# Normalised layer with state-space and gated recurrent branches, merged by gates

A Trainium2 kernel in Tile, and a series of changes to it. Each change is traced through the code, then its result is given.

The kernel handles 2048 tokens in two halves of 1024, each in two blocks of 512, and keeps the normalised input as high and low parts so that three matmuls give nearly fp32 products. Python generators emit the work: `weave` interleaves dense projections with side work such as `hgrn_core`, `hgrn_fin`, `ssm_build` and `ssm`, and then runs both generators to their end. The Tensor engine keeps the emitted order under `tc.manual_schedule`, while ready work on the other engines may move. On-chip tiles rotate by tag: eight `y` slots, twelve `s` slots, two `ev` slots, two slots for each `hp` tag, and four PSUM pools. Intermediates such as `u_d`, `y_d`, `sg_d` and the state-space tables pass through DRAM tiles, and tracked reads and writes of each tile order the engines.

## The inputs

The reference program's inputs, by name, type and shape:

~~~text
x: float32 [1, 2048, 1024]
norm_w: float32 [1, 1024]
w_in: float32 [1, 1024, 5632]
ssm_lambda_re: float32 [1, 32, 64]
ssm_lambda_im: float32 [1, 32, 64]
ssm_b_re: float32 [1, 32, 64, 16]
ssm_b_im: float32 [1, 32, 64, 16]
ssm_c_re: float32 [1, 32, 16, 64]
ssm_c_im: float32 [1, 32, 16, 64]
ssm_d: float32 [1, 32, 16]
ssm_log_dt: float32 [1, 32]
ssm_w_glu: float32 [1, 512, 512]
ssm_b_glu: float32 [1, 512]
hgrn_lb_logits: float32 [2, 512]
hgrn_norm_w: float32 [1, 512]
w_proj_a: float32 [1, 512, 1024]
w_proj_b: float32 [1, 512, 1024]
w_out: float32 [1, 1024, 1024]
final_norm_w: float32 [1024]
~~~

## The kernel

This version passes the check below. Parts that the changes do not touch are left out, as marked.

~~~python
import math
from contextlib import ExitStack
import numpy as np
import concourse.bass as bass
import concourse.tile as tile
from concourse import mybir
from concourse._compat import with_exitstack
from concourse.masks import make_identity
F32 = mybir.dt.float32
F32R = mybir.dt.float32r
I32 = mybir.dt.int32
U8 = mybir.dt.uint8
AF = mybir.ActivationFunctionType
ALU = mybir.AluOpType
PSUM = bass.MemoryType.PSUM
DRAM = bass.MemoryType.DRAM
L = 2048
D = 1024
HALF = 1024
NBLK = 2
G = 32
EPS = 1e-6
SL_U, SL_QF, SL_VO, SL_ZB, SL_ZA, SL_GA, SL_GB = 0, 2, 6, 10, 12, 14, 18
# ... lines 24 to 48 left out
):
    nc = tc.nc
    V = nc.vector
    S = nc.scalar
    P = nc.gpsimd
    mm = nc.tensor.matmul
    const = ctx.enter_context(tc.tile_pool(name="const", bufs=1))
    rp = ctx.enter_context(tc.tile_pool(name="rp", bufs=32))
    wpool = ctx.enter_context(tc.tile_pool(name="wpool", bufs=3))
    yp = ctx.enter_context(tc.tile_pool(name="yp", bufs=8))
    sp = ctx.enter_context(tc.tile_pool(name="sp", bufs=12))
    hp = ctx.enter_context(tc.tile_pool(name="hp", bufs=2))
    psd = ctx.enter_context(tc.tile_pool(name="psd", bufs=4, space=PSUM))
    psc = ctx.enter_context(tc.tile_pool(name="psc", bufs=2, space=PSUM))
    psm = ctx.enter_context(tc.tile_pool(name="psm", bufs=1, space=PSUM))
    pss = ctx.enter_context(tc.tile_pool(name="pss", bufs=1, space=PSUM))
    dram = ctx.enter_context(tc.tile_pool(name="dram", bufs=1, space=DRAM))
    w_d = dram.tile([128, G, 128], F32, name="w_d")
    v_d = dram.tile([128, G, 128], F32, name="v_d")
    m_d = dram.tile([128, G, 128], F32, name="m_d")
    e_d = dram.tile([128, G, 48], F32, name="e_d")
    u_d = [dram.tile([512, 8, 128], F32, name=f"u_d{a}") for a in range(2)]
    y_d = [[dram.tile([128, 4, 128], F32, name=f"y_d{a}_{b}") for b in range(8)] for a in range(2)]
    sg_d = [[dram.tile([128, HALF], F32, name=f"sg_d{a}_{j}") for j in range(16)] for a in range(2)]
    def s2(name):
        return sp.tile([128, 512], F32, name=name, tag="s")
    def y4(name):
        return yp.tile([128, 1024], F32, name=name, tag="y")
    def h2(name, tag):
        return hp.tile([128, 512], F32, name=name, tag=tag)
    def split(raw, hi, lo):
        S.activation(hi, raw, AF.Copy)
        V.tensor_tensor(lo, raw, hi.bitcast(F32), op=ALU.subtract)
    ident = const.tile([128, 128], F32, name="ident")
    make_identity(nc, ident)
    ones = const.tile([128, 128], F32, name="ones")
    P.memset(ones, 1.0)
    masks = const.tile([128, 6, 128], U8, name="masks")
    nw_t = const.tile([128, 8], F32, name="nw_t")
    bg_t = const.tile([128, 4], F32, name="bg_t")
    lb_t = const.tile([128, 2, 4], F32, name="lb_t")
    hnw_t = const.tile([128, 4], F32, name="hnw_t")
    d_t = const.tile([16, G], F32, name="d_t")
    r8 = const.tile([128, G], F32, name="r8")
    h0 = const.tile([128, G], F32, name="h0")
    lbp = const.tile([128, 2, 4], F32, name="lbp")
    carry = const.tile([128, 4, 128], F32, name="carry")
    s_buf = [const.tile([128, 4, 128], F32, name=f"s_buf{i}") for i in range(2)]
    small = const.tile([128, 256], F32, name="small")
    smi = const.tile([128, 64], I32, name="smi")
    nc.sync.dma_start(nw_t, nw)
    cnt = [0]
    def newton_rsqrt(ssq, n, inv_n, y):
        k = cnt[0] % 4
        cnt[0] += 1
        v = small[:, k * 32 : k * 32 + n]
        t = small[:, k * 32 + 16 : k * 32 + 16 + n]
        i = smi[:, k * 16 : k * 16 + n]
        V.tensor_scalar(v, ssq, inv_n, EPS, op0=ALU.mult, op1=ALU.add)
        V.tensor_scalar(i, v.bitcast(I32), 1, None, op0=ALU.logical_shift_right)
        V.tensor_scalar(y.bitcast(I32), i, -1.0, float(0x5F3759DF), op0=ALU.mult, op1=ALU.add)
        for _ in range(3):
            V.tensor_tensor(t, y, y, op=ALU.mult)
            V.scalar_tensor_tensor(t, t, -0.5, v, op0=ALU.mult, op1=ALU.mult)
            V.scalar_tensor_tensor(y, t, 1.5, y, op0=ALU.add, op1=ALU.mult)
    def exp32(x, e, t, ti):
        xc, k, r, p = t
        V.tensor_scalar(xc, x, -87.0, 88.0, op0=ALU.max, op1=ALU.min)
        V.tensor_scalar(k, xc, 1.0 / math.log(2.0), 12582912.0, op0=ALU.mult, op1=ALU.add)
        V.tensor_scalar(k, k, -12582912.0, None, op0=ALU.add)
# ... lines 119 to 126 left out
    XH = [[[None] * NBLK for _ in range(8)] for _ in range(2)]
    XL = [[[None] * NBLK for _ in range(8)] for _ in range(2)]
    rst = const.tile([128, 16], F32, name="rst")
    ssx = const.tile([128, 16], F32, name="ssx")
    def norm_stats(a, b):
        t0 = a * HALF + b * 512
        c0 = a * 8 + b * 4
        for i in range(4):
            if a == 0:
                xr = y4(f"xr{a}{b}{i}")
            else:
                xr = wpool.tile([128, 1024], F32, name=f"xr{a}{b}{i}", tag="wr", bufs=2)
            nc.sync.dma_start(xr, xn[t0 + i * 128 : t0 + (i + 1) * 128, :])
            S.activation(xr, xr, AF.Square, accum_out=ssx[:, c0 + i : c0 + i + 1])
        newton_rsqrt(ssx[:, c0 : c0 + 4], 4, 1.0 / D, rst[:, c0 : c0 + 4])
        dg = s2(f"dg{a}{b}")
        for i in range(4):
            V.tensor_scalar(dg[:, i * 128 : (i + 1) * 128], ident, rst[:, c0 + i : c0 + i + 1], None, op0=ALU.mult)
        return dg
    def norm_apply(a, b, dg):
        t0 = a * HALF + b * 512
        ps = pss.tile([128, 512], F32, name=f"psn{a}{b}", tag="pss")
# ... lines 149 to 151 left out
        for k in range(8):
            xr = s2(f"xtr{a}{b}{k}")
            nc.sync.dma_start(xr, xt[k, :, t0 : t0 + 512])
            V.scalar_tensor_tensor(xr, xr, nw_t[:, k : k + 1], rb, op0=ALU.mult, op1=ALU.mult)
            xh = rp.tile([128, 512], F32R, name=f"xh{a}{b}{k}", tag="r")
            xl = rp.tile([128, 512], F32R, name=f"xl{a}{b}{k}", tag="r")
            if a == 0 and b == 0 and k % 2 == 1:
                S.activation(xh, xr, AF.Copy)
                P.tensor_tensor(xl, xr, xh.bitcast(F32), op=ALU.subtract)
            else:
                split(xr, xh, xl)
            XH[a][k][b] = xh
            XL[a][k][b] = xl
    def load_w(src, shape, name):
        n = shape[1] * shape[2]
        raw = wpool.tile(shape, F32, name="r" + name, tag="wr", bufs=2)
        nc.sync.dma_start(raw, src)
        hi = wpool.tile(shape, F32R, name="h" + name, tag="wh")
        lo = wpool.tile(shape, F32R, name="l" + name, tag="wl")
        split(raw, hi, lo)
        return hi, lo
    def proj_feat(a, sl, evac, blks=(0, 1)):
        ps = {}
        for kh in range(2):
            hi, lo = load_w(wi[sl, kh], [128, 4, 256], f"w{a}_{sl}_{kh}{blks[0]}")
            for ft in range(2):
                for b in blks:
                    if kh == 0:
                        ps[ft, b] = psd.tile([128, 512], F32, name=f"pd{a}_{sl}_{ft}{b}", tag="psd")
                    o = ps[ft, b]
                    for k in range(4):
                        kk = kh * 4 + k
                        wh = hi[:, k, ft * 128 : (ft + 1) * 128]
                        wl = lo[:, k, ft * 128 : (ft + 1) * 128]
                        mm(o, wh, XH[a][kk][b], start=(kk == 0), stop=False)
                        mm(o, wh, XL[a][kk][b], start=False, stop=False)
                        mm(o, wl, XH[a][kk][b], start=False, stop=(kk == 7))
                    if kh == 1:
                        evac(ft, b, o)
                    yield
    def proj_tok(a, sl, evac):
        w = [load_w(wi[sl, kh], [128, 4, 256], f"w{a}_{sl}_{kh}") for kh in range(2)]
        for b in range(NBLK):
            ps = [None] * 4
            for kh in range(2):
                hi, lo = w[kh]
                for c in range(4):
                    if kh == 0:
                        ps[c] = psd.tile([128, 256], F32, name=f"pt{a}_{sl}_{b}{c}", tag="psd")
                    o = ps[c]
                    for k in range(4):
                        kk = kh * 4 + k
                        xh = XH[a][kk][b][:, c * 128 : (c + 1) * 128]
                        xl = XL[a][kk][b][:, c * 128 : (c + 1) * 128]
                        mm(o, xh, hi[:, k, :], start=(kk == 0), stop=False)
                        mm(o, xh, lo[:, k, :], start=False, stop=False)
                        mm(o, xl, hi[:, k, :], start=False, stop=(kk == 7))
                    if kh == 1:
                        evac(b, c, o)
                    if c % 2 == 1:
                        yield
    def proj_u(a):
        ut = {}
        for b in range(NBLK):
            for i in range(2):
                def evac(ft, b, ps, i=i):
                    f = i * 2 + ft
                    if b == 0:
                        ut[f] = yp.tile([128, 8, 128], F32, name=f"ut{a}{f}", tag="y")
                    S.activation(
                        ut[f][:, :, b * 64 : (b + 1) * 64], ps.rearrange("p (c s) -> p s c", s=8), AF.Copy
                    )
                    if b == 1:
                        nc.sync.dma_start(u_d[a][f * 128 : f * 128 + 128], ut[f])
                yield from proj_feat(a, SL_U + i, evac, (b,))
    def cmul_small(dst_re, dst_im, ar, ai, br, bi, t0, t1, eng):
        eng.tensor_tensor(t0, ar, br, op=ALU.mult)
        eng.tensor_tensor(t1, ai, bi, op=ALU.mult)
        eng.tensor_tensor(dst_re, t0, t1, op=ALU.subtract)
        eng.tensor_tensor(t0, ar, bi, op=ALU.mult)
        eng.tensor_tensor(t1, ai, br, op=ALU.mult)
        eng.tensor_tensor(dst_im, t0, t1, op=ALU.add)
    def small_params():
# ... lines 235 to 244 left out
        mx = small[:, 128:132]
        V.tensor_tensor(mx, lb_t[:, 0, :], lb_t[:, 1, :], op=ALU.max)
        df = small[:, 136:144].rearrange("p (a b) -> p a b", a=2)
        V.tensor_tensor(df, lb_t, mx.unsqueeze(1).to_broadcast([128, 2, 4]), op=ALU.subtract)
# ... lines 249 to 259 left out
    def ssm_build():
        A1 = sp.tile([128, 16, G], F32, name="A1", tag="s")
        A2 = sp.tile([128, 16, G], F32, name="A2", tag="s")
        col = [A1[:, i, :] for i in range(16)] + [A2[:, i, :] for i in range(16)]
        lr, li, dt, em, ar1, ai1, nr, cfr, cfi, den, q0, q1, q2, q3, e8 = col[:15]
        ti = smi[:, 16:48]
        for hh in range(2):
# ... lines 267 to 269 left out
        X1, X2, T1, T2 = [sp.tile([128, G, 16], F32, name=n, tag="s") for n in ("X1", "X2", "T1", "T2")]
# ... lines 271 to 324 left out
        s0, k0 = sn3[:, 0, :], cs3[:, 0, :]
        V.tensor_scalar(q1, em, 1.0, None, op0=ALU.add)
        V.tensor_tensor(ar1, q1, k0, op=ALU.mult)
        V.tensor_tensor(ai1, q1, s0, op=ALU.mult)
        V.tensor_tensor(nr, em, k0, op=ALU.mult)
        V.tensor_tensor(nr, nr, cm0, op=ALU.add)
# ... lines 331 to 342 left out
        AR = sp.tile([128, G, 16], F32, name="AR", tag="s")
        AI = sp.tile([128, G, 16], F32, name="AI", tag="s")
# ... lines 345 to 349 left out
        n = 1
        while n < 8:
            ta = tw[:, 0 : G * n].rearrange("p (g j) -> p g j", j=n)
            tb = tw[:, 512 : 512 + G * n].rearrange("p (g j) -> p g j", j=n)
# ... lines 354 to 364 left out
        EL = yp.tile([128, 2, G, 16], F32, name="EL", tag="y")
        EH = sp.tile([128, 2, G, 8], F32, name="EH", tag="s")
        for E, base, nn in ((EL, 1, 16), (EH, 5, 8)):
# ... lines 368 to 370 left out
            j = base
            while n < nn:
                ta = tw[:, 0 : G * n].rearrange("p (g j) -> p g j", j=n)
                tb = tw[:, 512 : 512 + G * n].rearrange("p (g j) -> p g j", j=n)
# ... lines 375 to 389 left out
        BB = sp.tile([128, G, 16], F32, name="BB", tag="s")
        BS = sp.tile([128, G, 16], F32, name="BS", tag="s")
# ... lines 392 to 400 left out
        P.tensor_tensor(BS, BS, t3, op=ALU.subtract)
        yield
        zt = s2("zt")
        P.memset(zt, 0.0)
# ... lines 405 to 410 left out
        for q in range(4):
            gs = slice(q * 8, q * 8 + 8)
            W = yp.tile([128, 8, 8, 16], F32, name=f"W{q}", tag="y")
            C = yp.tile([128, 8, 8, 16], F32, name=f"C{q}", tag="y")
            Tm = yp.tile([128, 8, 8, 16], F32, name=f"Tm{q}", tag="y")
            sh4 = [128, 8, 8, 16]
            pw = lambda A, lo: A[:, gs, lo : lo + 8].unsqueeze(3).to_broadcast(sh4)
            bv = lambda B: B[:, gs, :].unsqueeze(2).to_broadcast(sh4)
            P.tensor_tensor(C, pw(AR, 0), bv(T1), op=ALU.mult)
# ... lines 420 to 422 left out
            Tw = yp.tile([128, 8, 8, 16], F32, name=f"Tw{q}", tag="y")
            V.tensor_tensor(W, pw(AR, 8), bv(BB), op=ALU.mult)
            V.tensor_tensor(Tw, pw(AI, 8), bv(BS), op=ALU.mult)
            V.tensor_tensor(W, W, Tw, op=ALU.add)
            KT = yp.tile([16, 8, 128], F32, name=f"KT{q}", tag="y")
            WT = yp.tile([128, 8, 128], F32, name=f"WT{q}", tag="y")
            yield
            for half in range(2):
                ps = pss.tile([128, 4, 128], F32, name=f"psw{q}{half}", tag="pss")
                for j in range(4):
                    g = half * 4 + j
                    nc.tensor.transpose(ps[:, j, :], W[:, g].rearrange("p s q -> p (s q)"), ident)
                S.activation(WT[:, half * 4 : half * 4 + 4, :], ps, AF.Copy)
                ps = pss.tile([16, 4, 128], F32, name=f"psk{q}{half}", tag="pss")
                for j in range(4):
                    g = half * 4 + j
                    mm(ps[:, j, 0:16], BB[:, q * 8 + g, :], T1[:, q * 8 + g, :], start=True, stop=True)
                    mm(ps[:, j, 16:128], BB[:, q * 8 + g, :], C[:, g, 0:7, :].rearrange("p t q -> p (t q)"),
                       start=True, stop=True)
                S.activation(KT[:, half * 4 : half * 4 + 4, :], ps, AF.Copy)
            nc.sync.dma_start(w_d[:, gs, :], WT)
            dd = sp.tile([16, 8, 16], F32, name=f"dd{q}", tag="s")
            sh = [16, 8, 16]
            P.tensor_tensor(dd, ident[0:16, 0:16].unsqueeze(1).to_broadcast(sh),
                            d_t[:, gs].unsqueeze(2).to_broadcast(sh), op=ALU.mult)
            P.tensor_tensor(KT[:, :, 0:16], KT[:, :, 0:16], dd, op=ALU.add)
            for s in range(8):
                nc.sync.dma_start(m_d[s * 16 : s * 16 + 16, gs, 16 * s : 128], KT[:, :, 0 : 128 - 16 * s])
    def ssm_tabs(a, b):
        gs = slice(b * 4, b * 4 + 4)
        E = sp.tile([128, 4, 48], F32, name=f"E{a}{b}", tag="s")
        nc.sync.dma_start(E, e_d[:, gs, :])
        CC = sp.tile([128, 4, 8, 16], F32, name=f"CC{a}{b}", tag="s")
        SS = sp.tile([128, 4, 8, 16], F32, name=f"SS{a}{b}", tag="s")
        T = sp.tile([128, 4, 8, 16], F32, name=f"T{a}{b}", tag="s")
        sh = [128, 4, 8, 16]
        lr_ = E[:, :, 0:16].unsqueeze(2).to_broadcast(sh)
        li_ = E[:, :, 16:32].unsqueeze(2).to_broadcast(sh)
        hr_ = E[:, :, 32:40].unsqueeze(3).to_broadcast(sh)
        hi_ = E[:, :, 40:48].unsqueeze(3).to_broadcast(sh)
        P.tensor_tensor(CC, lr_, hr_, op=ALU.mult)
        P.tensor_tensor(T, li_, hi_, op=ALU.mult)
        P.tensor_tensor(CC, CC, T, op=ALU.subtract)
        V.tensor_tensor(SS, lr_, hi_, op=ALU.mult)
        T_ = sp.tile([128, 4, 8, 16], F32, name=f"T_{a}{b}", tag="s")
        V.tensor_tensor(T_, li_, hr_, op=ALU.mult)
        V.tensor_tensor(SS, SS, T_, op=ALU.add)
        U = yp.tile([128, 2, 4, 128], F32, name=f"UW{a}{b}", tag="y")
        VM = yp.tile([128, 2, 4, 128], F32, name=f"VM{a}{b}", tag="y")
        src = u_d[a][b * 64 : b * 64 + 64].rearrange("(g p) s c -> s p g c", p=16)
        for s in range(8):
            nc.sync.dma_start(U[s * 16 : s * 16 + 16, 0], src[s])
        nc.sync.dma_start(U[:, 1], w_d[:, gs, :])
        nc.sync.dma_start(VM[:, 0], v_d[:, gs, :])
        nc.sync.dma_start(VM[:, 1], m_d[:, gs, :])
        return CC, SS, T, T_, U[:, 0], U[:, 1], VM[:, 0], VM[:, 1]
    def ssm_batch(a, b, tabs):
        gs = slice(b * 4, b * 4 + 4)
        CC, SS, T, T_, U, Wt, Vt, Mt = tabs
        C2 = CC.rearrange("p g a b -> p g (a b)")
        S2 = SS.rearrange("p g a b -> p g (a b)")
        ps = pss.tile([128, 4, 128], F32, name=f"psg{a}{b}", tag="pss")
        for j in range(4):
            mm(ps[:, j, :], Wt[:, j, :], U[:, j, :], start=True, stop=True)
        t1 = T.rearrange("p g a b -> p g (a b)")
        t2 = T_.rearrange("p g a b -> p g (a b)")
        V.tensor_tensor(t1, ps, C2, op=ALU.mult)
        V.tensor_tensor(t2[0:64], ps[64:128], S2[64:128], op=ALU.mult)
        V.tensor_tensor(t2[64:128], ps[0:64], S2[0:64], op=ALU.mult)
        V.tensor_tensor(t1, t1, t2, op=ALU.add)
        if a == 0:
            p0 = None
        else:
            p0 = small[:, 192 + (b % 2) * 16 : 196 + (b % 2) * 16]
            p1 = small[:, 200 + (b % 2) * 16 : 204 + (b % 2) * 16]
# ... lines 498 to 502 left out
        for j in range(4):
            g = b * 4 + j
            V.tensor_tensor_scan(
                t2[:, j, :], r8[:, g : g + 1].to_broadcast([128, 128]), t1[:, j, :],
                0.0 if a == 0 else p0[:, j : j + 1], op0=ALU.mult, op1=ALU.add,
            )
        V.tensor_tensor(t1, t2, C2, op=ALU.mult)
        t3 = sp.tile([128, 4, 128], F32, name=f"t3{a}{b}", tag="s")
# ... lines 511 to 513 left out
        if a == 0:
            P.memset(Hs[:, :, 0:1], 0.0)
        else:
            P.tensor_copy(Hs[:, :, 0], hv)
        V.tensor_tensor(Hs[:, :, 1:128], t1[:, :, 0:127], t3[:, :, 0:127], op=ALU.subtract)
        if a == 0:
            V.tensor_tensor(h0[:, gs], t1[:, :, 127], t3[:, :, 127], op=ALU.subtract)
        yield
        py = pss.tile([128, 4, 128], F32, name=f"psy{a}{b}", tag="pss")
        for j in range(4):
            mm(py[:, j, :], Mt[:, j, :], U[:, j, :], start=True, stop=False)
            mm(py[:, j, :], Vt[:, j, :], Hs[:, j, :], start=False, stop=True)
        Yt = t1
        S.activation(Yt, py, AF.Copy)
        nc.sync.dma_start(y_d[a][b], Yt)
        yield
    def ssm(a, q0, q1):
        tabs = ssm_tabs(a, q0)
        prev = None
        for q in range(q0, q1):
            g = ssm_batch(a, q, tabs)
            next(g)
            yield
            if prev is not None:
                next(prev)
                yield
            if q + 1 < q1:
                tabs = ssm_tabs(a, q + 1)
            prev = g
        yield
        next(prev)
        yield
    YA = [[None] * 4 for _ in range(2)]
    YB = [[None] * 4 for _ in range(2)]
    def zb_pair(a, i):
        def evac(ft, b, ps):
            h = i * 2 + ft
            if b == 0:
                YB[a][h] = y4(f"yb{a}{h}")
            y = YB[a][h][:, b * 512 : (b + 1) * 512]
            S.activation(y, ps, AF.Sigmoid)
            V.scalar_tensor_tensor(y, ps, hnw_t[:, h : h + 1], y, op0=ALU.mult, op1=ALU.mult)
        yield from proj_feat(a, SL_ZB + i, evac)
    st_prev = [None]
    HT = {}
    def head_proj(a, h):
        Ft = [h2(f"F{a}{h}{b}", "F") for b in range(NBLK)]
        Qt = [h2(f"Q{a}{h}{b}", "Q") for b in range(NBLK)]
        def evac(ft, b, ps):
            if ft == 0:
                S.activation(Qt[b], ps, AF.Sigmoid)
                V.tensor_tensor(Qt[b], Qt[b], ps, op=ALU.mult)
            else:
                S.activation(Ft[b], ps, AF.Sigmoid)
                V.tensor_scalar(Ft[b], Ft[b], lbp[:, 1, h : h + 1], lbp[:, 0, h : h + 1], op0=ALU.mult, op1=ALU.add)
        yield from proj_feat(a, SL_QF + h, evac)
        Vt = [h2(f"V{a}{h}{b}", "V") for b in range(NBLK)]
        Og = [h2(f"O{a}{h}{b}", "O") for b in range(NBLK)]
        def evac2(b, c, ps):
            S.activation(Vt[b][:, c * 128 : (c + 1) * 128], ps[:, 0:128], AF.Copy)
            S.activation(Og[b][:, c * 128 : (c + 1) * 128], ps[:, 128:256], AF.Sigmoid)
        HT[a, h] = (Ft, Qt, Vt, Og)
        yield from proj_tok(a, SL_VO + h, evac2)
    ssq = const.tile([128, 16], F32, name="ssq")
    rso = const.tile([128, 16], F32, name="rso")
    OO = {}
    def ch(t, c):
        return t[:, c * 128 : (c + 1) * 128]
    def hgrn_block(a, h, b):
# ... lines 583 to 585 left out
        K = h2("K" + n, "K")
# ... lines 587 to 592 left out
        for lv in range(9):
            if lv <= 7:
                ps = psc.tile([128, 4, 128], F32, name=f"sc{n}_{lv}", tag="psc")
# ... lines 596 to 611 left out
            else:
                ps = psm.tile([128, 512], F32, name=f"pk{n}", tag="psm")
                for c in range(4):
                    nc.tensor.transpose(ch(ps, c), ch(K, c), ident)
                KT = h2("KT" + n, "x")
# ... lines 617 to 620 left out
            elif lv <= 7:
# ... lines 622 to 632 left out
                m *= 2
            yield
        ps = psm.tile([128, 512], F32, name=f"pv{n}", tag="psm")
        for c in range(4):
            mm(ch(ps, c), ch(KT, c), ch(Vv, c), start=True, stop=True)
        st = h2("st" + n, "st")
        pv = None if (a == 0 and b == 0) else (carry[:, h, :] if b == 0 else st_prev[0])
        prevs = []
        for c in range(4):
            prevs.append(pv)
            if pv is None:
                V.tensor_copy(ch(st, c), ch(ps, c))
            else:
                V.scalar_tensor_tensor(ch(st, c), pv, tot[:, c : c + 1], ch(ps, c), op0=ALU.mult, op1=ALU.add)
            pv = ch(st, c)
        st_prev[0] = pv
        if a == 0 and b == NBLK - 1:
            P.tensor_copy(carry[:, h, :], pv)
        yield
        ps = psm.tile([128, 512], F32, name=f"po{n}", tag="psm")
        for c in range(4):
            mm(ch(ps, c), Sb[:, c, :], ch(Vv, c), start=True, stop=(prevs[c] is None))
            if prevs[c] is not None:
                mm(ch(ps, c), ch(Q, c), prevs[c], start=False, stop=True)
        oo = h2("oo" + n, "oo")
# ... lines 658 to 660 left out
        for c in range(4):
            i = o8 + b * 4 + c
            S.activation(ch(jk, c), ch(oo, c), AF.Square, accum_out=ssq[:, i : i + 1])
        yield
    def hgrn_core(a, h):
        o8 = (h % 2) * 8
        gens = [hgrn_block(a, h, b) for b in range(NBLK)]
        for st in range(11):
            for b in range(NBLK):
                next(gens[b])
                yield
        newton_rsqrt(ssq[:, o8 : o8 + 8], 8, 1.0 / 128, rso[:, o8 : o8 + 8])
    def hgrn_fin(a, h):
        o8 = (h % 2) * 8
        for b in range(NBLK):
            ys = h2(f"ys{a}{h}{b}", "x")
            for c in range(4):
                i = o8 + b * 4 + c
                V.tensor_scalar(ch(ys, c), ch(OO[a, h, b], c), rso[:, i : i + 1], None, op0=ALU.mult)
            ps = psm.tile([128, 512], F32, name=f"py{a}{h}{b}", tag="psm")
            for c in range(4):
                nc.tensor.transpose(ch(ps, c), ch(ys, c), ident)
            y = YB[a][h][:, b * 512 : (b + 1) * 512]
            V.tensor_tensor(y, y, ps, op=ALU.mult)
            yield
    GE = 2.0 * math.sqrt(2.0 / math.pi)
    def gelu(a, i):
        ya = y4(f"ya{a}{i}")
        YA[a][i] = ya
        yy = wpool.tile([128, 8, 128], F32, name=f"yy{a}{i}", tag="ev", bufs=2)
        for g in range(8):
            src = y_d[a][i * 2 + g // 4][:, g % 4, :]
            nc.sync.dma_start(yy[g * 16 : g * 16 + 16], src.rearrange("(t p) c -> p t c", p=16))
        S.activation(ya.rearrange("p (c t) -> p t c", t=8), yy, AF.Copy)
        q = yy.rearrange("p t c -> p (t c)")
        S.activation(q, ya, AF.Square)
        V.tensor_scalar(q, q, 0.044715, 1.0, op0=ALU.mult, op1=ALU.add)
        P.tensor_tensor(q, q, ya, op=ALU.mult)
        S.activation(q, q, AF.Sigmoid, scale=GE)
        P.tensor_tensor(ya, ya, q, op=ALU.mult)
    def glu(a):
        GH = {}
        w = [load_w(wg[i], [128, 4, 256], f"g{a}{i}") for i in range(2)]
        for b in range(NBLK):
            for k in range(4):
                gh = sp.tile([128, 512], F32R, name=f"gh{a}{b}{k}", tag="s")
                gl = sp.tile([128, 512], F32R, name=f"gl{a}{b}{k}", tag="s")
                split(YA[a][k][:, b * 512 : (b + 1) * 512], gh, gl)
                GH[k] = (gh, gl)
            for j in range(4):
                hi, lo = w[j // 2]
                ps = psd.tile([128, 512], F32, name=f"pg{a}{b}{j}", tag="psd")
                fs = slice((j % 2) * 128, (j % 2) * 128 + 128)
                for k in range(4):
                    gh, gl = GH[k]
                    mm(ps, hi[:, k, fs], gh, start=(k == 0), stop=False)
                    mm(ps, hi[:, k, fs], gl, start=False, stop=False)
                    mm(ps, lo[:, k, fs], gh, start=False, stop=(k == 3))
                t = s2(f"gs{a}{b}{j}")
                S.activation(t, ps, AF.Sigmoid, bias=bg_t[:, j : j + 1])
                yn = YA[a][j][:, b * 512 : (b + 1) * 512]
                P.tensor_tensor(yn, yn, t, op=ALU.mult)
                yield
    def za_proj(a, i):
        def evac(ft, b, ps):
            t = s2(f"za{a}{i}{ft}{b}")
            S.activation(t, ps, AF.Sigmoid)
            V.tensor_tensor(t, t, ps, op=ALU.mult)
            yn = YA[a][i * 2 + ft][:, b * 512 : (b + 1) * 512]
            P.tensor_tensor(yn, yn, t, op=ALU.mult)
        yield from proj_feat(a, SL_ZA + i, evac)
    def gate(a, br, i):
        tt = {}
        def evac(ft, b, ps):
            if b == 0:
                tt[ft] = wpool.tile([128, 1024], F32, name=f"sg{a}{i}{br}{ft}", tag="ev", bufs=2)
            S.activation(tt[ft][:, b * 512 : (b + 1) * 512], ps, AF.Sigmoid)
            if b == 1:
                nc.sync.dma_start(sg_d[a][br * 8 + i * 2 + ft], tt[ft])
        yield from proj_feat(a, (SL_GA, SL_GB)[br] + i, evac)
    def y_split(a, b):
        bs = slice(b * 512, b * 512 + 512)
        YH, YL = [], []
        for k in range(8):
            y = (YA[a][k] if k < 4 else YB[a][k - 4])[:, bs]
            yh = rp.tile([128, 512], F32R, name=f"yh{a}{b}{k}", tag="r")
            yl = rp.tile([128, 512], F32R, name=f"yl{a}{b}{k}", tag="r")
            split(y, yh, yl)
            YH.append(yh)
            YL.append(yl)
        return YH, YL
    def merge(a, b, ys, ms):
        bs = slice(b * 512, b * 512 + 512)
        YH, YL = ys
        MH, ML = ms
        for jj in range(4):
            wa = load_w(wp[0, jj], [128, 4, 256], f"pa{a}{b}{jj}")
            wb = load_w(wp[1, jj], [128, 4, 256], f"pb{a}{b}{jj}")
            for f in range(2):
# ... lines 760 to 762 left out
                for br, (hi, lo) in ((0, wa), (1, wb)):
                    sg = s2(f"sgl{a}{b}{j}{br}")
                    nc.sync.dma_start(sg, sg_d[a][br * 8 + j][:, bs])
                    ps = psd.tile([128, 512], F32, name=f"pp{a}{b}{j}{br}", tag="psd")
                    for k in range(4):
                        yh, yl = YH[br * 4 + k], YL[br * 4 + k]
                        mm(ps, hi[:, k, fs], yh, start=(k == 0), stop=False)
                        mm(ps, hi[:, k, fs], yl, start=False, stop=False)
                        mm(ps, lo[:, k, fs], yh, start=False, stop=(k == 3))
                    V.tensor_tensor(sg, sg, ps, op=ALU.mult)
                    res.append(sg)
                P.tensor_tensor(res[0], res[0], res[1], op=ALU.add)
                if b == 1:
                    mh = rp.tile([128, 512], F32R, name=f"mh{a}{b}{j}", tag="r")
                    ml = rp.tile([128, 512], F32R, name=f"ml{a}{b}{j}", tag="r")
                else:
                    tg = ("F", "Q", "V", "O", "K", "t", "x", "oo")[j]
                    mh = hp.tile([128, 512], F32R, name=f"mh{a}{b}{j}", tag=tg)
                    ml = hp.tile([128, 512], F32R, name=f"ml{a}{b}{j}", tag=tg)
                split(res[0], mh, ml)
                MH.append(mh)
                ML.append(ml)
                yield
    def out_proj(a, b, ms):
        MH, ML = ms
# ... lines 788 to 793 left out
        for nh in range(2):
            if nh == 1:
                yield
            ps = [None] * 4
            for kp in range(4):
                hi, lo = load_w(wo[nh, kp], [128, 2, 512], f"o{a}{b}{nh}{kp}")
                for tt in range(4):
                    if kp == 0:
                        ps[tt] = psd.tile([128, 512], F32, name=f"pf{a}{b}{nh}{tt}", tag="psd")
                    ts_ = slice(tt * 128, tt * 128 + 128)
                    for k in range(2):
                        kk = kp * 2 + k
                        mm(ps[tt], MH[kk][:, ts_], hi[:, k, :], start=(kk == 0), stop=False)
                        mm(ps[tt], MH[kk][:, ts_], lo[:, k, :], start=False, stop=False)
                        mm(ps[tt], ML[kk][:, ts_], hi[:, k, :], start=False, stop=(kk == 7))
                    if kp == 3:
                        xr = h2(f"xr{a}{b}{nh}{tt}", "st")
                        nc.sync.dma_start(xr, xn[t0 + tt * 128 : t0 + tt * 128 + 128, nh * 512 : nh * 512 + 512])
                        hh = s2(f"hh{a}{b}{nh}{tt}")
                        V.tensor_tensor(hh, xr, ps[tt], op=ALU.add)
                        hs[nh, tt] = hh
                        S.activation(xr, hh, AF.Square, accum_out=fss[:, nh * 4 + tt : nh * 4 + tt + 1])
        fw = []
        for nh in range(2):
            fw.append(s2(f"fw{a}{b}{nh}"))
            nc.sync.dma_start(fw[nh], fnw[0:1, nh * 512 : nh * 512 + 512].partition_broadcast(128))
        step = 1 if last else 4
        for t1 in range(0, 4, step):
            V.tensor_tensor(fs4[:, t1 : t1 + step], fss[:, t1 : t1 + step], fss[:, 4 + t1 : 4 + t1 + step], op=ALU.add)
            newton_rsqrt(fs4[:, t1 : t1 + step], step, 1.0 / D, frs[:, t1 : t1 + step])
            for tt in range(t1, t1 + step):
                for nh in range(2):
                    hh = hs[nh, tt]
                    V.scalar_tensor_tensor(hh, hh, frs[:, tt : tt + 1], fw[nh], op0=ALU.mult, op1=ALU.mult)
                    nc.sync.dma_start(out[t0 + tt * 128 : t0 + tt * 128 + 128, nh * 512 : nh * 512 + 512], hh)
    def run(*gens):
        for g in gens:
            for _ in g:
                pass
    def seq(*gens):
        for g in gens:
            yield from g
    def weave(dense, nd, side, ns, lead=0):
        done = 0
        for i in range(nd):
            next(dense, None)
            want = min(ns, max(0, (i + 1 - lead)) * ns // max(1, nd - lead))
            while done < want:
                next(side, None)
                done += 1
        run(dense, side)
    with tc.manual_schedule(engines={mybir.EngineType.PE}):
        dg0 = norm_stats(0, 0)
        norm_apply(0, 0, dg0)
        dg1 = norm_stats(0, 1)
        for a in range(2):
            pu = proj_u(a)
            for _ in range(4):
                next(pu)
            norm_apply(a, 1, dg1)
            run(pu)
            if a == 0:
                small_params()
                build = ssm_build()
                next(build)
            run(head_proj(a, 0))
            weave(seq(gate(a, 0, 0), gate(a, 1, 0), zb_pair(a, 0)), 24, hgrn_core(a, 0), 22)
            if a == 0:
                weave(head_proj(a, 1), 16, seq(hgrn_fin(a, 0), build), 7, 2)
            else:
                weave(head_proj(a, 1), 16, hgrn_fin(a, 0), 2, 2)
            weave(seq(gate(a, 0, 1), gate(a, 1, 1), zb_pair(a, 1)), 24, hgrn_core(a, 1), 22)
            weave(head_proj(a, 2), 16, seq(hgrn_fin(a, 1), ssm(a, 0, 4)), 11, 2)
            weave(seq(gate(a, 0, 2), gate(a, 1, 2), gate(a, 0, 3)), 24, hgrn_core(a, 2), 22)
            weave(head_proj(a, 3), 16, seq(hgrn_fin(a, 2), ssm(a, 4, 8)), 11, 2)
            for i in range(4):
                gelu(a, i)
            weave(seq(gate(a, 1, 3), glu(a), za_proj(a, 0)), 24, hgrn_core(a, 3), 22)
            weave(za_proj(a, 1), 8, hgrn_fin(a, 3), 2, 4)
            y0 = y_split(a, 0)
            y1 = y_split(a, 1)
            m0, m1 = ([], []), ([], [])
            run(merge(a, 0, y0, m0))
            g1 = merge(a, 1, y1, m1)
            next(g1)
            next(g1)
            o0 = out_proj(a, 0, m0)
            next(o0)
            run(g1)
            if a == 0:
                dg0 = norm_stats(1, 0)
                dg1 = norm_stats(1, 1)
            run(o0)
            if a == 0:
                norm_apply(1, 0, dg0)
            run(out_proj(a, 1, m1))
_OUTS = [((1, L, D), "float32")]
def _prepare(inp):
# ... lines 892 to 895 left out
    cols = {"u": 0, "za": 512, "q": 1024, "f": 1536, "i": 2048, "og": 2560, "zb": 3072, "ga": 3584, "gb": 4608}
    def two(n, i, n2=None, i2=None):
        if n2 is None:
            return [w[:, cols[n] + i * 256 : cols[n] + i * 256 + 256]]
        return [w[:, cols[n] + i * 128 : cols[n] + i * 128 + 128], w[:, cols[n2] + i * 128 : cols[n2] + i * 128 + 128]]
    parts = []
    for i in range(2):
# ... lines 903 to 945 left out
def kernel(**inputs):
# ... lines 947 to 950 left out
    for name, a in _prepare(inputs).items():
        arrays[f"in_{name}_dram"] = a
        args.append(nc.dram_tensor(f"in_{name}_dram", a.shape, mybir.dt.from_np(a.dtype), kind="ExternalInput").ap())
    o = nc.dram_tensor("out_0_dram", (L, D), F32, kind="ExternalOutput")
# ... lines 955 to 960 left out
~~~

## The check

Each version is built for the chip and then run in the instruction-level simulator with its race detector on. The run must end, and the outputs must be finite and agree with the reference within bounds. A version can fail by a data race (a PSUM bank conflict among them), a semaphore race, a deadlock, NaN or inf, wrong values, a read of memory that it has not written, or a refusal by the build. The simulator fills memory that was never written with NaN and refuses most reads of bytes that still belong to an earlier tile. Tile gives a tile its slot at its first write; tiles of one tag take their slots in the order in which the code first writes them, while other ready work may be reordered; a deadlock over slots is found when the kernel is built.

## Change 1, to the kernel above

~~~diff
--- before.py
+++ after.py
@@ -135,7 +135,7 @@
             if a == 0:
                 xr = y4(f"xr{a}{b}{i}")
             else:
-                xr = wpool.tile([128, 1024], F32, name=f"xr{a}{b}{i}", tag="wr", bufs=2)
+                xr = wpool.tile([128, 1024], F32, name=f"xr{a}{b}{i}", tag="ev", bufs=2)
             nc.sync.dma_start(xr, xn[t0 + i * 128 : t0 + (i + 1) * 128, :])
             S.activation(xr, xr, AF.Square, accum_out=ssx[:, c0 + i : c0 + i + 1])
         newton_rsqrt(ssx[:, c0 : c0 + 4], 4, 1.0 / D, rst[:, c0 : c0 + 4])
~~~

In `norm_stats`, the second half's row tiles `xr` move from tag `wr` to tag `ev`, still with two buffers. Two things are to be checked: whether the `ev` slots last held by `gate` and `gelu` tiles are released without waiting on anything ordered after `norm_stats(1, 0)`, and whether `xr` fits the slot size and rotation that `yy` and the `sg` tiles share.

In half 0 the driver emits `gelu(a, 0)` to `gelu(a, 3)` and then `gate(a, 1, 3)`, all ahead of `y_split`. A `yy` tile is last read by `P.tensor_tensor(ya, ya, q, op=ALU.mult)`. Each of the gate's two `sg` tiles is filled by the Sigmoid evacuations for `b` 0 and 1 and last read by `nc.sync.dma_start(sg_d[a][br * 8 + i * 2 + ft], tt[ft])` in the same `evac`. None of these instructions uses `xr`, `ssx` or `rst`, so both `ev` slots come free from work emitted before `norm_stats(1, 0)`.

`xr` holds 1024 floats per partition, 4096 bytes. `yy` with 8 × 128 floats and `sg` with 1024 are the same size, and all ask for `bufs=2`. Eight `xr` tiles rotate, four per call. Each is written by its DMA from `xn`, squared in place with its sum going to `ssx` columns 8 to 15, and never read again. Tile i + 2 therefore waits only on the Square of tile i. The next `ev` tiles, from `gate(1, 0, 0)`, come after all eight, so no wait points at later work.

Verdict: it passes the check.

Result: the version passed the check.

## Change 2, to the kernel above

This one passes the check and is taken as given; some later changes start from it.

~~~diff
--- before.py
+++ after.py
@@ -695,9 +695,9 @@
         q = yy.rearrange("p t c -> p (t c)")
         S.activation(q, ya, AF.Square)
         V.tensor_scalar(q, q, 0.044715, 1.0, op0=ALU.mult, op1=ALU.add)
-        P.tensor_tensor(q, q, ya, op=ALU.mult)
+        V.tensor_tensor(q, q, ya, op=ALU.mult)
         S.activation(q, q, AF.Sigmoid, scale=GE)
-        P.tensor_tensor(ya, ya, q, op=ALU.mult)
+        V.tensor_tensor(ya, ya, q, op=ALU.mult)
     def glu(a):
         GH = {}
         w = [load_w(wg[i], [128, 4, 256], f"g{a}{i}") for i in range(2)]
~~~

## Change 3, to the kernel above

~~~diff
--- before.py
+++ after.py
@@ -426,7 +426,6 @@
             V.tensor_tensor(W, W, Tw, op=ALU.add)
             KT = yp.tile([16, 8, 128], F32, name=f"KT{q}", tag="y")
             WT = yp.tile([128, 8, 128], F32, name=f"WT{q}", tag="y")
-            yield
             for half in range(2):
                 ps = pss.tile([128, 4, 128], F32, name=f"psw{q}{half}", tag="pss")
                 for j in range(4):
~~~

The change removes the `yield` in each `q` round of `ssm_build`, before the transposes of `W`. Two things are to be checked: whether the Tensor engine's fixed order never puts a transpose ahead of matmuls on which its `W` depends, and whether the six `y` tiles of each round find slots beside the live `YB` tiles without a circular wait.

`W` is computed by three Vector instructions from `AR`, `AI`, `BB` and `BS`, all of which stand above it in the same generator. `weave` spends its first two side steps on `hgrn_fin`; the third, at `i` 7, now emits the rounds back to back. The head matmuls that come after them fill `psd` tiles and are emptied into `F`, `Q`, `V` and `O` tiles, none of which `ssm_build` reads. Each transpose therefore waits only on work emitted before it; the Tensor engine may idle there, but it is not waiting on its own later matmuls.

Two `YB` tiles are live, from `zb_pair(a, 0)`; `zb_pair(a, 1)` belongs to the next `weave`. With `W`, `C`, `Tm`, `Tw`, `WT` and `KT` that makes 2 + 6 = 8. `Tw` falls free with `V.tensor_tensor(W, W, Tw, op=ALU.add)`, `W` with the eight transposes, `C` and `Tm` with the `psk` matmuls and the left-out lines above them, and `WT` and `KT` with their DMAs to `w_d` and `m_d`. The copies that empty the single `pss` buffer find `WT` and `KT` inside the eight. A round's releases precede the next round, so no circle forms.

Verdict: it passes the check.

Result: the version passed the check.

## Change 4, on top of change 2

~~~diff
--- before.py
+++ after.py
@@ -135,7 +135,7 @@
             if a == 0:
                 xr = y4(f"xr{a}{b}{i}")
             else:
-                xr = wpool.tile([128, 1024], F32, name=f"xr{a}{b}{i}", tag="wr", bufs=2)
+                xr = wpool.tile([128, 1024], F32, name=f"xr{a}{b}{i}", tag="ev", bufs=2)
             nc.sync.dma_start(xr, xn[t0 + i * 128 : t0 + (i + 1) * 128, :])
             S.activation(xr, xr, AF.Square, accum_out=ssx[:, c0 + i : c0 + i + 1])
         newton_rsqrt(ssx[:, c0 : c0 + 4], 4, 1.0 / D, rst[:, c0 : c0 + 4])
@@ -426,13 +426,13 @@
             V.tensor_tensor(W, W, Tw, op=ALU.add)
             KT = yp.tile([16, 8, 128], F32, name=f"KT{q}", tag="y")
             WT = yp.tile([128, 8, 128], F32, name=f"WT{q}", tag="y")
-            yield
             for half in range(2):
                 ps = pss.tile([128, 4, 128], F32, name=f"psw{q}{half}", tag="pss")
                 for j in range(4):
                     g = half * 4 + j
                     nc.tensor.transpose(ps[:, j, :], W[:, g].rearrange("p s q -> p (s q)"), ident)
                 S.activation(WT[:, half * 4 : half * 4 + 4, :], ps, AF.Copy)
+                yield
                 ps = pss.tile([16, 4, 128], F32, name=f"psk{q}{half}", tag="pss")
                 for j in range(4):
                     g = half * 4 + j
@@ -440,6 +440,7 @@
                     mm(ps[:, j, 16:128], BB[:, q * 8 + g, :], C[:, g, 0:7, :].rearrange("p t q -> p (t q)"),
                        start=True, stop=True)
                 S.activation(KT[:, half * 4 : half * 4 + 4, :], ps, AF.Copy)
+                yield
             nc.sync.dma_start(w_d[:, gs, :], WT)
             dd = sp.tile([16, 8, 16], F32, name=f"dd{q}", tag="s")
             sh = [16, 8, 16]
@@ -463,10 +464,10 @@
         P.tensor_tensor(CC, lr_, hr_, op=ALU.mult)
         P.tensor_tensor(T, li_, hi_, op=ALU.mult)
         P.tensor_tensor(CC, CC, T, op=ALU.subtract)
-        V.tensor_tensor(SS, lr_, hi_, op=ALU.mult)
+        P.tensor_tensor(SS, lr_, hi_, op=ALU.mult)
         T_ = sp.tile([128, 4, 8, 16], F32, name=f"T_{a}{b}", tag="s")
-        V.tensor_tensor(T_, li_, hr_, op=ALU.mult)
-        V.tensor_tensor(SS, SS, T_, op=ALU.add)
+        P.tensor_tensor(T_, li_, hr_, op=ALU.mult)
+        P.tensor_tensor(SS, SS, T_, op=ALU.add)
         U = yp.tile([128, 2, 4, 128], F32, name=f"UW{a}{b}", tag="y")
         VM = yp.tile([128, 2, 4, 128], F32, name=f"VM{a}{b}", tag="y")
         src = u_d[a][b * 64 : b * 64 + 64].rearrange("(g p) s c -> s p g c", p=16)
@@ -528,6 +529,9 @@
         nc.sync.dma_start(y_d[a][b], Yt)
         yield
     def ssm(a, q0, q1):
+        def done(q):
+            for i in {1: (0,), 3: (1,), 7: (2, 3)}.get(q, ()):
+                gelu(a, i)
         tabs = ssm_tabs(a, q0)
         prev = None
         for q in range(q0, q1):
@@ -536,12 +540,14 @@
             yield
             if prev is not None:
                 next(prev)
+                done(q - 1)
                 yield
             if q + 1 < q1:
                 tabs = ssm_tabs(a, q + 1)
             prev = g
         yield
         next(prev)
+        done(q1 - 1)
         yield
     YA = [[None] * 4 for _ in range(2)]
     YB = [[None] * 4 for _ in range(2)]
@@ -833,6 +839,16 @@
     def seq(*gens):
         for g in gens:
             yield from g
+    def mix(g1, n1, g2, n2, lo=0, hi=None):
+        hi = n1 if hi is None else hi
+        done = 0
+        for i in range(n1):
+            next(g1, None)
+            yield
+            while done < min(n2, max(0, i + 1 - lo) * n2 // (hi - lo)):
+                next(g2, None)
+                done += 1
+                yield
     def weave(dense, nd, side, ns, lead=0):
         done = 0
         for i in range(nd):
@@ -859,16 +875,18 @@
             run(head_proj(a, 0))
             weave(seq(gate(a, 0, 0), gate(a, 1, 0), zb_pair(a, 0)), 24, hgrn_core(a, 0), 22)
             if a == 0:
-                weave(head_proj(a, 1), 16, seq(hgrn_fin(a, 0), build), 7, 2)
+                weave(head_proj(a, 1), 16, seq(hgrn_fin(a, 0), build), 19, 2)
+                weave(seq(gate(a, 0, 1), gate(a, 1, 1), gate(a, 0, 2)), 24, hgrn_core(a, 1), 22)
+                weave(head_proj(a, 2), 16, seq(hgrn_fin(a, 1), ssm(a, 0, 3)), 9, 2)
+                weave(seq(gate(a, 1, 2), gate(a, 0, 3), gate(a, 1, 3)), 24, mix(hgrn_core(a, 2), 22, ssm(a, 3, 5), 5), 27)
+                weave(head_proj(a, 3), 16, seq(ssm(a, 5, 8)), 7, 2)
             else:
-                weave(head_proj(a, 1), 16, hgrn_fin(a, 0), 2, 2)
-            weave(seq(gate(a, 0, 1), gate(a, 1, 1), zb_pair(a, 1)), 24, hgrn_core(a, 1), 22)
-            weave(head_proj(a, 2), 16, seq(hgrn_fin(a, 1), ssm(a, 0, 4)), 11, 2)
-            weave(seq(gate(a, 0, 2), gate(a, 1, 2), gate(a, 0, 3)), 24, hgrn_core(a, 2), 22)
-            weave(head_proj(a, 3), 16, seq(hgrn_fin(a, 2), ssm(a, 4, 8)), 11, 2)
-            for i in range(4):
-                gelu(a, i)
-            weave(seq(gate(a, 1, 3), glu(a), za_proj(a, 0)), 24, hgrn_core(a, 3), 22)
+                weave(head_proj(a, 1), 16, seq(hgrn_fin(a, 0), ssm(a, 0, 3)), 9, 2)
+                weave(seq(gate(a, 0, 1), gate(a, 1, 1), gate(a, 0, 2)), 24, hgrn_core(a, 1), 22)
+                weave(head_proj(a, 2), 16, seq(hgrn_fin(a, 1), ssm(a, 3, 6)), 9, 2)
+                weave(seq(gate(a, 1, 2), gate(a, 0, 3), gate(a, 1, 3)), 24, hgrn_core(a, 2), 22)
+                weave(head_proj(a, 3), 16, ssm(a, 6, 8), 5, 2)
+            weave(seq(zb_pair(a, 1), glu(a), za_proj(a, 0)), 24, mix(hgrn_core(a, 3), 22, hgrn_fin(a, 2), 2, 9, 13), 24)
             weave(za_proj(a, 1), 8, hgrn_fin(a, 3), 2, 4)
             y0 = y_split(a, 0)
             y1 = y_split(a, 1)
~~~

The change rebuilds the driver around a new `mix`, calls `gelu` from `ssm`, adds yields in `ssm_build`, and moves table products to GPSIMD and `xr` to `ev`. Two things are to be checked: whether the live `UW`, `VM`, `YA` and `YB` tiles fit the eight `y` slots, and whether everything in `hgrn_core`, `newton_rsqrt` into `rso` included, is emitted before `hgrn_fin` reads it.

`zb_pair(a, 0)` leaves two `YB` tiles, and the other two come only after `ssm` has ended. Two overlapping batches hold four `UW` and `VM` tiles. `done` adds one `YA` tile after batch 1, one after batch 3 and two after batch 7. The later batches thus see at most 2 + 4 + 2 = 8 tiles, and afterwards four `YA` and four `YB` make 8. The slots suffice.

`hgrn_core` yields 11 × 2 = 22 times and calls `newton_rsqrt` after the last yield, so it needs a 23rd resumption. As a direct side of `weave` it gets that from `run(dense, side)`. `mix` calls `next(g1, None)` exactly `n1` = 22 times and returns, leaving the generator suspended. For `hgrn_core(0, 2)` and for `hgrn_core(a, 3)` in both halves, `newton_rsqrt` is never emitted.

`hgrn_fin(0, 2)` then scales by `rso[:, 0:8]`, last written for head 0, and `hgrn_fin(a, 3)` by `rso[:, 8:16]`, last written for head 1. Those columns are finite and initialised, so no NaN or refused read appears. The heads carry another head's normalisation into `YB`, and the output values are wrong.

Verdict: it gives wrong values.

Result: the version gave wrong values.

~~~text
output 0 (1, 2048, 1024): relative error 1.306e-01 (under 2e-2 is asked for); farthest at (0, 200, 145): 34.833194732666016 for -16.873458862304688
~~~

## Change 5, on top of change 2

~~~diff
--- before.py
+++ after.py
@@ -135,7 +135,7 @@
             if a == 0:
                 xr = y4(f"xr{a}{b}{i}")
             else:
-                xr = wpool.tile([128, 1024], F32, name=f"xr{a}{b}{i}", tag="wr", bufs=2)
+                xr = wpool.tile([128, 1024], F32, name=f"xr{a}{b}{i}", tag="ev", bufs=2)
             nc.sync.dma_start(xr, xn[t0 + i * 128 : t0 + (i + 1) * 128, :])
             S.activation(xr, xr, AF.Square, accum_out=ssx[:, c0 + i : c0 + i + 1])
         newton_rsqrt(ssx[:, c0 : c0 + 4], 4, 1.0 / D, rst[:, c0 : c0 + 4])
@@ -426,13 +426,13 @@
             V.tensor_tensor(W, W, Tw, op=ALU.add)
             KT = yp.tile([16, 8, 128], F32, name=f"KT{q}", tag="y")
             WT = yp.tile([128, 8, 128], F32, name=f"WT{q}", tag="y")
-            yield
             for half in range(2):
                 ps = pss.tile([128, 4, 128], F32, name=f"psw{q}{half}", tag="pss")
                 for j in range(4):
                     g = half * 4 + j
                     nc.tensor.transpose(ps[:, j, :], W[:, g].rearrange("p s q -> p (s q)"), ident)
                 S.activation(WT[:, half * 4 : half * 4 + 4, :], ps, AF.Copy)
+                yield
                 ps = pss.tile([16, 4, 128], F32, name=f"psk{q}{half}", tag="pss")
                 for j in range(4):
                     g = half * 4 + j
@@ -440,6 +440,7 @@
                     mm(ps[:, j, 16:128], BB[:, q * 8 + g, :], C[:, g, 0:7, :].rearrange("p t q -> p (t q)"),
                        start=True, stop=True)
                 S.activation(KT[:, half * 4 : half * 4 + 4, :], ps, AF.Copy)
+                yield
             nc.sync.dma_start(w_d[:, gs, :], WT)
             dd = sp.tile([16, 8, 16], F32, name=f"dd{q}", tag="s")
             sh = [16, 8, 16]
@@ -463,10 +464,10 @@
         P.tensor_tensor(CC, lr_, hr_, op=ALU.mult)
         P.tensor_tensor(T, li_, hi_, op=ALU.mult)
         P.tensor_tensor(CC, CC, T, op=ALU.subtract)
-        V.tensor_tensor(SS, lr_, hi_, op=ALU.mult)
+        P.tensor_tensor(SS, lr_, hi_, op=ALU.mult)
         T_ = sp.tile([128, 4, 8, 16], F32, name=f"T_{a}{b}", tag="s")
-        V.tensor_tensor(T_, li_, hr_, op=ALU.mult)
-        V.tensor_tensor(SS, SS, T_, op=ALU.add)
+        P.tensor_tensor(T_, li_, hr_, op=ALU.mult)
+        P.tensor_tensor(SS, SS, T_, op=ALU.add)
         U = yp.tile([128, 2, 4, 128], F32, name=f"UW{a}{b}", tag="y")
         VM = yp.tile([128, 2, 4, 128], F32, name=f"VM{a}{b}", tag="y")
         src = u_d[a][b * 64 : b * 64 + 64].rearrange("(g p) s c -> s p g c", p=16)
@@ -528,6 +529,9 @@
         nc.sync.dma_start(y_d[a][b], Yt)
         yield
     def ssm(a, q0, q1):
+        def done(q):
+            for i in {1: (0,), 3: (1,), 7: (2, 3)}.get(q, ()):
+                gelu(a, i)
         tabs = ssm_tabs(a, q0)
         prev = None
         for q in range(q0, q1):
@@ -536,12 +540,14 @@
             yield
             if prev is not None:
                 next(prev)
+                done(q - 1)
                 yield
             if q + 1 < q1:
                 tabs = ssm_tabs(a, q + 1)
             prev = g
         yield
         next(prev)
+        done(q1 - 1)
         yield
     YA = [[None] * 4 for _ in range(2)]
     YB = [[None] * 4 for _ in range(2)]
~~~

The change moves `xr` to `ev` and the `SS` products to GPSIMD, re-places the yields in `ssm_build`, and calls `gelu` from `ssm` while the driver's loop stays. Two things are to be checked: whether the `YA` tiles from both sets of `gelu` calls find `y` slots beside `YB`, `UW` and `VM`, and whether `weave` still runs `ssm_build` to its end before `ssm` reads its tables.

Both `zb_pair` calls precede `ssm(a, 0, 4)`, so four `YB` tiles are live, and two overlapping batches hold four more. After batch 1, `done` writes a `ya` in a slot that this batch's `py` matmuls released. Then 4 `YB`, `UW` and `VM` of batch 2, `ya` and the next `UW` make 8, and the next `VM` takes the slot of `ya`. That `ya` is last touched by its own `V.tensor_tensor(ya, ya, q, op=ALU.mult)`, because the driver's loop rebinds `YA[a][i]` before `glu` reads it. Its inputs come from `y_d` tiles stored by batches already emitted. The loop's own four `ya` tiles then stand beside four `YB`, again 8, and recompute from an unchanged `y_d`.

`ssm_build` now yields 4 × 2 × 2 = 16 times in its rounds. The `weave` under `head_proj(a, 1)` takes 7 side steps, 2 from `hgrn_fin` and 5 from `build`. Its closing `run(dense, side)` then emits the other 11 steps and the tail. `ssm_tabs(0, 0)` is emitted two `weave` calls later, and its DMA reads of the table tiles are ordered after those writes.

Verdict: it passes the check.

Result: the version passed the check.

## Change 6, on top of change 5

~~~diff
--- before.py
+++ after.py
@@ -135,7 +135,7 @@
             if a == 0:
                 xr = y4(f"xr{a}{b}{i}")
             else:
-                xr = wpool.tile([128, 1024], F32, name=f"xr{a}{b}{i}", tag="ev", bufs=2)
+                xr = wpool.tile([128, 1024], F32, name=f"xr{a}{b}{i}", tag="wr", bufs=2)
             nc.sync.dma_start(xr, xn[t0 + i * 128 : t0 + (i + 1) * 128, :])
             S.activation(xr, xr, AF.Square, accum_out=ssx[:, c0 + i : c0 + i + 1])
         newton_rsqrt(ssx[:, c0 : c0 + 4], 4, 1.0 / D, rst[:, c0 : c0 + 4])
@@ -839,6 +839,17 @@
     def seq(*gens):
         for g in gens:
             yield from g
+    def mix(g1, n1, g2, n2, lo=0, hi=None):
+        hi = n1 if hi is None else hi
+        done = 0
+        for i in range(n1):
+            next(g1, None)
+            yield
+            while done < min(n2, max(0, i + 1 - lo) * n2 // (hi - lo)):
+                next(g2, None)
+                done += 1
+                yield
+        run(g1, g2)
     def weave(dense, nd, side, ns, lead=0):
         done = 0
         for i in range(nd):
@@ -865,16 +876,18 @@
             run(head_proj(a, 0))
             weave(seq(gate(a, 0, 0), gate(a, 1, 0), zb_pair(a, 0)), 24, hgrn_core(a, 0), 22)
             if a == 0:
-                weave(head_proj(a, 1), 16, seq(hgrn_fin(a, 0), build), 7, 2)
+                weave(head_proj(a, 1), 16, seq(hgrn_fin(a, 0), build), 19, 2)
+                weave(seq(gate(a, 0, 1), gate(a, 1, 1), gate(a, 0, 2)), 24, hgrn_core(a, 1), 22)
+                weave(head_proj(a, 2), 16, seq(hgrn_fin(a, 1), ssm(a, 0, 3)), 9, 2)
+                weave(seq(gate(a, 1, 2), gate(a, 0, 3), gate(a, 1, 3)), 24, mix(hgrn_core(a, 2), 22, ssm(a, 3, 5), 5), 27)
+                weave(head_proj(a, 3), 16, seq(ssm(a, 5, 8)), 7, 2)
             else:
-                weave(head_proj(a, 1), 16, hgrn_fin(a, 0), 2, 2)
-            weave(seq(gate(a, 0, 1), gate(a, 1, 1), zb_pair(a, 1)), 24, hgrn_core(a, 1), 22)
-            weave(head_proj(a, 2), 16, seq(hgrn_fin(a, 1), ssm(a, 0, 4)), 11, 2)
-            weave(seq(gate(a, 0, 2), gate(a, 1, 2), gate(a, 0, 3)), 24, hgrn_core(a, 2), 22)
-            weave(head_proj(a, 3), 16, seq(hgrn_fin(a, 2), ssm(a, 4, 8)), 11, 2)
-            for i in range(4):
-                gelu(a, i)
-            weave(seq(gate(a, 1, 3), glu(a), za_proj(a, 0)), 24, hgrn_core(a, 3), 22)
+                weave(head_proj(a, 1), 16, seq(hgrn_fin(a, 0), ssm(a, 0, 3)), 9, 2)
+                weave(seq(gate(a, 0, 1), gate(a, 1, 1), gate(a, 0, 2)), 24, hgrn_core(a, 1), 22)
+                weave(head_proj(a, 2), 16, seq(hgrn_fin(a, 1), ssm(a, 3, 6)), 9, 2)
+                weave(seq(gate(a, 1, 2), gate(a, 0, 3), gate(a, 1, 3)), 24, hgrn_core(a, 2), 22)
+                weave(head_proj(a, 3), 16, ssm(a, 6, 8), 5, 2)
+            weave(seq(zb_pair(a, 1), glu(a), za_proj(a, 0)), 24, mix(hgrn_core(a, 3), 22, hgrn_fin(a, 2), 2, 9, 13), 24)
             weave(za_proj(a, 1), 8, hgrn_fin(a, 3), 2, 4)
             y0 = y_split(a, 0)
             y1 = y_split(a, 1)
~~~

The change returns `xr` to `wr` and rebuilds the driver around a `mix` that ends in `run(g1, g2)`, dropping the separate `gelu` loop. Two things are to be checked: whether `rso` is written by `newton_rsqrt` before each `hgrn_fin` reads it, and whether `hgrn_fin(a, 2)` reads its `OO` tiles before `hgrn_core(a, 3)` needs their `oo` slots.

`hgrn_core` yields 22 times and calls `newton_rsqrt` on the 23rd resumption. `hgrn_core(a, 0)`, `hgrn_core(a, 1)` and `hgrn_core(1, 2)` are sides of `weave`, whose `run(dense, side)` supplies it. `hgrn_core(0, 2)` and `hgrn_core(a, 3)` get 22 resumptions from `mix` and the rest from `run(g1, g2)`, which `weave` reaches by resuming `mix` after its 27 or 24 steps. Each `hgrn_fin` is emitted in a later `weave` than its core. Head 2 uses `rso[:, 0:8]` and head 3 uses `rso[:, 8:16]`, so the core running beside `hgrn_fin(a, 2)` leaves its columns alone.

The two `oo` slots hold head 2's tiles, and head 3 writes its own in the 11th stage of each block, resumptions 21 and 22. With `lo` 9 and `hi` 13, `max(0, i + 1 - lo) * n2 // (hi - lo)` becomes 1 at `i` 10 and 2 at `i` 12. The `OO` reads are therefore emitted after resumptions 11 and 13. By the first, 12 dense steps have passed the 8 of `zb_pair(a, 1)`, so `YB[a][2]` is complete. Both slots are released by work that precedes the new `oo` tiles.

Verdict: it passes the check.

Result: the version passed the check.

## Change 7, on top of change 5

~~~diff
--- before.py
+++ after.py
@@ -426,13 +426,13 @@
             V.tensor_tensor(W, W, Tw, op=ALU.add)
             KT = yp.tile([16, 8, 128], F32, name=f"KT{q}", tag="y")
             WT = yp.tile([128, 8, 128], F32, name=f"WT{q}", tag="y")
+            yield
             for half in range(2):
                 ps = pss.tile([128, 4, 128], F32, name=f"psw{q}{half}", tag="pss")
                 for j in range(4):
                     g = half * 4 + j
                     nc.tensor.transpose(ps[:, j, :], W[:, g].rearrange("p s q -> p (s q)"), ident)
                 S.activation(WT[:, half * 4 : half * 4 + 4, :], ps, AF.Copy)
-                yield
                 ps = pss.tile([16, 4, 128], F32, name=f"psk{q}{half}", tag="pss")
                 for j in range(4):
                     g = half * 4 + j
@@ -701,9 +701,9 @@
         q = yy.rearrange("p t c -> p (t c)")
         S.activation(q, ya, AF.Square)
         V.tensor_scalar(q, q, 0.044715, 1.0, op0=ALU.mult, op1=ALU.add)
-        V.tensor_tensor(q, q, ya, op=ALU.mult)
+        P.tensor_tensor(q, q, ya, op=ALU.mult)
         S.activation(q, q, AF.Sigmoid, scale=GE)
-        V.tensor_tensor(ya, ya, q, op=ALU.mult)
+        P.tensor_tensor(ya, ya, q, op=ALU.mult)
     def glu(a):
         GH = {}
         w = [load_w(wg[i], [128, 4, 256], f"g{a}{i}") for i in range(2)]
~~~

The change moves one `yield` in `ssm_build` from after the `WT` copy to before the `half` loop and returns the two `gelu` products to GPSIMD. Two things are to be checked: whether `psw` and `psk` can alternate in the single `pss` buffer under the new Tensor-engine order, and whether the GPSIMD products release `yy` and `ya` without waiting on later users of `ev` or `y`.

`psw` and `psk` each take 4 × 128 × 4 = 2048 bytes per partition, one PSUM bank, and `pss` has one buffer. In each half the Tensor engine now runs four transposes and eight `psk` matmuls with no other work between. The first `psk` matmul waits for the copy of `psw` into `WT`, which needs those transposes and a `y` slot. Two `YB` tiles with `W`, `C`, `Tm`, `Tw`, `WT` and `KT` make 8, so the slot exists. The remaining inner yield follows the copy into `KT`, and `weave` inserts only `head_proj` matmuls there, which write `psd`. The two tiles alternate without a circle.

`q` lies in `wpool` and `ya` in `yp`, both SBUF. The Trainium skill's page "PSUM — Partial Sum Buffer" bars GPSIMD from PSUM, and neither tile lies there. The first product waits on `V.tensor_scalar`, the second on the Sigmoid, and both write tiles that already own slots. The second product is the last access of `yy` and of each `ya` that the driver's loop replaces. In the driver's loop `yy` of call i + 2 therefore waits on call i, and the loop's four `ya` tiles fit beside four `YB`. No release waits on a later user.

Verdict: it passes the check.

Result: the version passed the check.

## Change 8, on top of change 5

~~~diff
--- before.py
+++ after.py
@@ -839,6 +839,17 @@
     def seq(*gens):
         for g in gens:
             yield from g
+    def mix(g1, n1, g2, n2, lo=0, hi=None):
+        hi = n1 if hi is None else hi
+        done = 0
+        for i in range(n1):
+            next(g1, None)
+            yield
+            while done < min(n2, max(0, i + 1 - lo) * n2 // (hi - lo)):
+                next(g2, None)
+                done += 1
+                yield
+        run(g1, g2)
     def weave(dense, nd, side, ns, lead=0):
         done = 0
         for i in range(nd):
@@ -865,16 +876,18 @@
             run(head_proj(a, 0))
             weave(seq(gate(a, 0, 0), gate(a, 1, 0), zb_pair(a, 0)), 24, hgrn_core(a, 0), 22)
             if a == 0:
-                weave(head_proj(a, 1), 16, seq(hgrn_fin(a, 0), build), 7, 2)
+                weave(head_proj(a, 1), 16, seq(hgrn_fin(a, 0), build), 19, 2)
+                weave(seq(gate(a, 0, 1), gate(a, 1, 1), gate(a, 0, 2)), 24, hgrn_core(a, 1), 22)
+                weave(head_proj(a, 2), 16, seq(hgrn_fin(a, 1), ssm(a, 0, 3)), 9, 2)
+                weave(seq(gate(a, 1, 2), gate(a, 0, 3), gate(a, 1, 3)), 24, mix(hgrn_core(a, 2), 22, ssm(a, 3, 5), 5), 27)
+                weave(head_proj(a, 3), 16, seq(ssm(a, 5, 8)), 7, 2)
             else:
-                weave(head_proj(a, 1), 16, hgrn_fin(a, 0), 2, 2)
-            weave(seq(gate(a, 0, 1), gate(a, 1, 1), zb_pair(a, 1)), 24, hgrn_core(a, 1), 22)
-            weave(head_proj(a, 2), 16, seq(hgrn_fin(a, 1), ssm(a, 0, 4)), 11, 2)
-            weave(seq(gate(a, 0, 2), gate(a, 1, 2), gate(a, 0, 3)), 24, hgrn_core(a, 2), 22)
-            weave(head_proj(a, 3), 16, seq(hgrn_fin(a, 2), ssm(a, 4, 8)), 11, 2)
-            for i in range(4):
-                gelu(a, i)
-            weave(seq(gate(a, 1, 3), glu(a), za_proj(a, 0)), 24, hgrn_core(a, 3), 22)
+                weave(head_proj(a, 1), 16, seq(hgrn_fin(a, 0), ssm(a, 0, 3)), 9, 2)
+                weave(seq(gate(a, 0, 1), gate(a, 1, 1), gate(a, 0, 2)), 24, hgrn_core(a, 1), 22)
+                weave(head_proj(a, 2), 16, seq(hgrn_fin(a, 1), ssm(a, 3, 6)), 9, 2)
+                weave(seq(gate(a, 1, 2), gate(a, 0, 3), gate(a, 1, 3)), 24, hgrn_core(a, 2), 22)
+                weave(head_proj(a, 3), 16, ssm(a, 6, 8), 5, 2)
+            weave(seq(zb_pair(a, 1), glu(a), za_proj(a, 0)), 24, mix(hgrn_core(a, 3), 22, hgrn_fin(a, 2), 2, 9, 13), 24)
             weave(za_proj(a, 1), 8, hgrn_fin(a, 3), 2, 4)
             y0 = y_split(a, 0)
             y1 = y_split(a, 1)
~~~

The change rebuilds the driver around a `mix` that ends in `run(g1, g2)`, drops the separate `gelu` loop, and keeps `xr` on `ev`. Two things are to be checked: whether `gelu`'s `yy` tiles, the `gate` tiles and `xr` rotate through the two `ev` slots without a circular wait, and whether both generators in each `mix` finish before their results are read.

In half 0, `ssm(a, 3, 5)` reaches `gelu(a, 1)` on its third resumption, step 14 + 3 = 17 of `mix`. `weave` allows 15 × 27 // 24 = 16 steps at `i` 14 and 18 at `i` 15, so 16 dense steps come first. Those are all of `gate(a, 1, 2)` and `gate(a, 0, 3)`, whose four `sg` tiles are already handed to their DMAs. `yy` needs `y_d[a][2]` and `y_d[a][3]`, stored by batches emitted earlier, and ends with its own product. Two `sg` tiles, the `yy` of `gelu(a, 2)` and `gelu(a, 3)`, and eight `xr` tiles follow, each `xr` freed by its Square. Half 1 calls `gelu` under `head_proj`, which uses no `ev`. Every wait for the two slots is on an earlier tile.

`hgrn_core` needs 23 resumptions to emit `newton_rsqrt`. `mix` gives 22, and `run(g1, g2)` gives the last when `weave` runs its side out. `ssm(a, 3, 5)` ends its second batch before its fifth yield, and `hgrn_fin(a, 2)` has two yields. `hgrn_fin(0, 2)` and `hgrn_fin(a, 3)` belong to later `weave` calls, and `gelu(a, 2)` and `gelu(a, 3)` precede `glu`. Both generators are complete before their readers.

Verdict: it passes the check.

Result: the version passed the check.
